# A change to a kernel

A Trainium2 kernel in Tile. Each change is traced through the code before it is run; then its result is given, and at the end why.

## The inputs

From the reference program:

~~~python
D_MODEL = 1024
BATCH = 1
SEQ = 1024
DEPTH = 1
CHUNK = 64
N_MIXERS = 3
N_LAYERS_A = len(range(0, DEPTH, N_MIXERS))
N_LAYERS_B = len(range(1, DEPTH, N_MIXERS))
N_LAYERS_C = len(range(2, DEPTH, N_MIXERS))
RMS_EPS = 1e-6
D_FF = 4 * D_MODEL
CONV_W = 4
GDN_DK = 128
GDN_DV = 128
GDN_HEADS = D_MODEL // GDN_DK
GDN_QK = GDN_HEADS * GDN_DK
GDN_V = GDN_HEADS * GDN_DV
GDN_CONV_CH = 2 * GDN_QK + GDN_V
GDN_IN = GDN_CONV_CH + GDN_V + 2 * GDN_HEADS
S5_GROUP = 16
S5_GROUPS = D_MODEL // S5_GROUP
S5_STATE = 64
M2_INNER = 2 * D_MODEL
M2_HEAD_DIM = 64
M2_HEADS = M2_INNER // M2_HEAD_DIM
M2_GROUPS = 8
M2_HPG = M2_HEADS // M2_GROUPS
M2_STATE = 128
M2_BC = M2_GROUPS * M2_STATE
M2_CONV_CH = M2_INNER + 2 * M2_BC
M2_IN = M2_INNER + M2_CONV_CH + M2_HEADS
kernel_name = "hybrid_gdn_s5_ssd_trunk"
~~~

The reference program's inputs, by name, type and shape:

~~~text
x: float32 [1, 1024, 1024]
norm_mix_g: float32 [1, 1024]
norm_mlp_g: float32 [1, 1024]
mlp_w1: float32 [1, 1024, 4096]
mlp_w2: float32 [1, 4096, 1024]
gdn_w_in: float32 [1, 1024, 4112]
gdn_conv_w: float32 [1, 4, 3072]
gdn_a_log: float32 [1, 8]
gdn_dt_bias: float32 [1, 8]
gdn_o_norm_g: float32 [1, 128]
gdn_w_out: float32 [1, 1024, 1024]
s5_w_in: float32 [0, 1024, 1024]
s5_lam_re: float32 [0, 64, 64]
s5_lam_im: float32 [0, 64, 64]
s5_log_dt: float32 [0, 64]
s5_b_re: float32 [0, 64, 64, 16]
s5_b_im: float32 [0, 64, 64, 16]
s5_c_re: float32 [0, 64, 16, 64]
s5_c_im: float32 [0, 64, 16, 64]
s5_d: float32 [0, 1024]
s5_w_out: float32 [0, 1024, 2048]
m2_w_in: float32 [0, 1024, 6176]
m2_conv_w: float32 [0, 4, 4096]
m2_conv_b: float32 [0, 4096]
m2_dt_bias: float32 [0, 32]
m2_a_log: float32 [0, 32]
m2_d: float32 [0, 32]
m2_norm_g: float32 [0, 2048]
m2_w_out: float32 [0, 2048, 1024]
final_norm_g: float32 [1024]
~~~

## The kernel

This version passes the check below. Lines that stand in the diff are not repeated here, as marked.

~~~python
from contextlib import ExitStack
import concourse.bass as bass
import concourse.tile as tile
from concourse import mybir
from concourse.masks import make_identity
from concourse._compat import with_exitstack
F32 = mybir.dt.float32
F32R = mybir.dt.float32r
AF = mybir.ActivationFunctionType
ALU = mybir.AluOpType
P = 128
T = 1024
D = 1024
KT = D // P
NT = T // P
H = 8
# ... lines 17 to 22 stand in the diff
    tc: tile.TileContext,
    x, g_mix, g_mlp, w1, w2, w_in, conv_w, a_log, dt_bias, g_o, w_out, g_fin,
    out,
):
    nc = tc.nc
    MUL, ADD, SUB = ALU.mult, ALU.add, ALU.subtract
    x = x[0]
    out = out[0]
    w_in = w_in[0]
    w_out = w_out[0]
# ... lines 33 to 39 stand in the diff
    def ps_gemm(name):
        return ps.tile([P, T], F32, tag="gemm", name=name, bufs=2)
    def ps_tp(name):
        return ps.tile([P, 512], F32, tag="tp", name=name, bufs=2)
    ident = const.tile([P, P], F32, tag="ident", name="ident")
# ... lines 45 to 51 stand in the diff
    gm = const.tile([P, H, NT], F32, tag="gm", name="gm")
    grow_d = dram.tile([H, T], F32, tag="grow_d", name="grow_d")
    def rsqrt_pool(dst, src, n):
        nc.gpsimd.tensor_tensor(out=dst, in0=src, in1=mhalf[:, :n], op=ALU.pow)
    def split(h_ap, l_ap, src, eng):
        if eng == "act":
            nc.scalar.copy(h_ap, src)
        elif eng == "pool":
            nc.gpsimd.tensor_scalar(out=h_ap, in0=src, scalar1=1.0, scalar2=1.0, op0=MUL, op1=MUL)
# ... lines 61 to 82 stand in the diff
        rsqrt_pool(ss[:, 1:2], ss[:, 0:1], 1)
        nc.vector.scalar_tensor_tensor(out=hs, in0=src, scalar=ss[:, 1:2], in1=g_bc, op0=MUL, op1=MUL)
        for q in range(2):
            tp = ps_tp(f"tpn_{name}_{q}")
            for j in range(4):
                kt = 4 * q + j
                nc.tensor.transpose(tp[:, j * P : j * P + P], hs[:, kt * P : kt * P + P], ident)
            dh = dstT[:, 0, 4 * q : 4 * q + 4, t * P : t * P + P]
            dl = dstT[:, 1, 4 * q : 4 * q + 4, t * P : t * P + P]
            tv = tp.rearrange("p (j m) -> p j m", m=P)
            nc.scalar.copy(dh, tv)
            nc.vector.tensor_tensor(out=dl, in0=tv, in1=dh.bitcast(F32), op=SUB)
# ... lines 95 to 112 stand in the diff
        nc.sync.dma_start(nea, a_log.partition_broadcast(P))
        nc.scalar.activation(nea, nea, AF.Exp)
        rab = sp.tile([P, KT, 16], F32, tag="rab", name="rab")
        nc.sync.dma_start(rab, w_in[:, 4096:4112].rearrange("(kt p) m -> p kt m", p=P))
        wab = sp.tile([P, KT, 32], F32R, tag="wab", name="wab")
        split(wab[:, :, 0:16], wab[:, :, 16:32], rab, "dve")
        pab = ps_gemm("pab")
        for half in range(2):
            o = pab[0:32, half * 512 : half * 512 + 512]
            for kt in range(KT):
                for hl in range(2):
                    nc.tensor.matmul(o, wab[:, kt, :], xT[:, hl, kt, half * 512 : half * 512 + 512],
                                     start=(kt == 0 and hl == 0), stop=(kt == KT - 1 and hl == 1))
        abT = sp.tile([32, T], F32, tag="abT", name="abT")
        nc.scalar.copy(abT, pab[0:32, :])
        tab = ps_tp("tab")
        for t in range(NT):
            nc.tensor.transpose(tab[:, t * 32 : t * 32 + 32], abT[:, t * P : t * P + P], ident[0:32, 0:32])
        ab2 = sp.tile([P, NT, 32], F32, tag="ab2", name="ab2")
        nc.scalar.copy(ab2.rearrange("p t c -> p (t c)"), tab[:, 0 : NT * 32])
        tt = sp.tile([P, NT, 16], F32, tag="tt", name="tt")
        nc.vector.tensor_tensor(out=tt, in0=ab2[:, :, 0:16], in1=ab2[:, :, 16:32], op=ADD)
        nc.vector.tensor_tensor(out=tt[:, :, 0:8], in0=tt[:, :, 0:8],
                                in1=dtb.unsqueeze(1).broadcast_to([P, NT, H]), op=ADD)
        nc.vector.tensor_scalar(out=tt[:, :, 8:16], in0=tt[:, :, 8:16], scalar1=-1.0, scalar2=0.0, op0=MUL, op1=ADD)
        ea = sp.tile([P, NT, 16], F32, tag="ea", name="ea")
        ua = sp.tile([P, NT, 16], F32, tag="ua", name="ua")
        la = sp.tile([P, NT, 16], F32, tag="la", name="la")
        ra = sp.tile([P, NT, 16], F32, tag="ra", name="ra")
        nc.vector.tensor_scalar(out=ea, in0=tt, scalar1=-1.0, scalar2=0.0, op0=MUL, op1=ADD)
        nc.vector.tensor_tensor(out=ea, in0=ea, in1=tt, op=ALU.max)
        nc.scalar.activation(ea, ea, AF.Exp, scale=-1.0)
        nc.vector.tensor_scalar(out=ua, in0=ea, scalar1=1.0, scalar2=0.0, op0=ADD, op1=ADD)
        nc.scalar.activation(la, ua, AF.Ln)
        nc.vector.scalar_tensor_tensor(out=ea, in0=ua, scalar=-1.0, in1=ea, op0=ADD, op1=SUB)
        nc.vector.reciprocal(ra, ua)
        nc.vector.tensor_tensor(out=ea, in0=ea, in1=ra, op=MUL)
        nc.vector.tensor_tensor(out=la, in0=la, in1=ea, op=SUB)
        nc.vector.scalar_tensor_tensor(out=la, in0=tt, scalar=0.0, in1=la, op0=ALU.max, op1=ADD)
        gg = sp.tile([P, H, NT], F32, tag="gg", name="gg")
        nc.vector.scalar_tensor_tensor(out=gg.rearrange("p h t -> p t h"), in0=la[:, :, 0:8], scalar=-1.0,
                                       in1=nea.unsqueeze(1).broadcast_to([P, NT, H]), op0=MUL, op1=MUL)
        up = sp.tile([P, P], F32, tag="up", name="up")
        nc.gpsimd.memset(up, 1.0)
        nc.gpsimd.affine_select(out=up, in_=up, pattern=[[1, P]], compare_op=ALU.is_ge, fill=0.0,
                                base=0, channel_multiplier=-1)
        nc.vector.tensor_scalar(out=up[0:64, :], in0=up[0:64, :], scalar1=-1.0, scalar2=0.0, op0=ADD, op1=ADD)
        lo = sp.tile([P, P], F32, tag="lo", name="lo")
        hi = sp.tile([P, P], F32, tag="hi", name="hi")
        nc.vector.memset(lo, 0.0)
        nc.vector.memset(hi, 0.0)
        nc.vector.memset(lo[0:64, :], 1.0)
        nc.vector.memset(hi[64:128, :], 1.0)
        pg = ps_tp("pg")
        gv = gg.rearrange("p h t -> p (h t)")
        for i, m in enumerate((up, lo, hi)):
            nc.tensor.matmul(pg[:, i * 64 : i * 64 + 64], m, gv, start=True, stop=True)
        gs = sp.tile([P, 3, 64], F32, tag="gs", name="gs")
        nc.vector.tensor_copy(gs.rearrange("p a b -> p (a b)"), pg[:, 0:192])
        nc.vector.tensor_copy(gm.rearrange("p h t -> p (h t)"), gs[:, 1])
        nc.vector.scalar_tensor_tensor(out=nb, in0=gs[:, 0].rearrange("p (h t) -> p h t", t=NT), scalar=-1.0,
                                       in1=la[:, :, 8:16].rearrange("p t h -> p h t"), op0=MUL, op1=SUB)
        nc.vector.tensor_tensor(out=kd.rearrange("p h t -> p (h t)"), in0=gs[:, 2],
                                in1=nb.rearrange("p h t -> p (h t)"), op=ADD)
        nc.scalar.activation(kd, kd, AF.Exp)
        nc.vector.tensor_tensor(out=cd.rearrange("p h t -> p (h t)"), in0=gs[:, 1], in1=gs[:, 2], op=ADD)
        nc.scalar.activation(cd, cd, AF.Exp)
        tg = ps_tp("tg")
        nc.tensor.transpose(tg[0:64, 0:P], gs[:, 0], ident)
        gT = sp.tile([64, P], F32, tag="gT", name="gT")
        nc.vector.tensor_copy(gT, tg[0:64, 0:P])
        nc.sync.dma_start(grow_d.rearrange("h (t i) -> (h t) i", i=P), gT)
    gdn = tc.tile_pool(name="gdn", bufs=1)
    gp = gdn.__enter__()
    def conv_silu(pt, ct, name):
        r = gp.tile([P, T], F32, tag="conv", name=f"conv_{name}", bufs=3)
        w = lambda i: pvec[:, i * 24 + ct : i * 24 + ct + 1]
        nc.scalar.activation(r, pt, AF.Copy, scale=w(3))
        for s in (1, 2, 3):
            nc.vector.scalar_tensor_tensor(out=r[:, s:], in0=pt[:, : T - s], scalar=w(3 - s), in1=r[:, s:],
                                           op0=MUL, op1=ADD)
        nc.scalar.activation(r, r, AF.Silu)
        return r
    def decay_rows(h, name):
        gbc = gp.tile([P, NT, P], F32, tag="gbc", name=f"gbc_{name}", bufs=1)
        nc.sync.dma_start(gbc.rearrange("p c i -> p (c i)"), grow_d[h].partition_broadcast(P))
        dm = gp.tile([P, NT, P], F32, tag="dm", name=f"dm_{name}", bufs=2)
        nc.gpsimd.affine_select(out=dm, in_=gbc, pattern=[[0, NT], [1, P]], compare_op=ALU.is_ge, fill=-1e30,
                                base=0, channel_multiplier=-1)
        for c in range(NT):
# ... lines 203 to 214 stand in the diff
            tp = ps_tp(f"tpk{h}_{q}")
            for j in range(4):
                c = 4 * q + j
                nc.tensor.transpose(tp[:, j * P : j * P + P], kc[:, c * P : c * P + P], ident)
            nc.scalar.copy(kn[:, 4 * q : 4 * q + 4, :].rearrange("p c d -> p (c d)"), tp)
        for c in range(NT):
            nc.scalar.activation(sq, kn[:, c, :], AF.Square, accum_out=ssk[:, 0, c : c + 1])
# ... lines 222 to 234 stand in the diff
                c = 4 * q + j
                nc.tensor.matmul(tp[:, j * P : j * P + P], kT[:, c, :], kT[:, c, :], start=True, stop=True)
            s = slice(4 * q, 4 * q + 4)
            nc.vector.tensor_tensor(out=X[:, s, :].rearrange("p c d -> p (c d)"), in0=tp,
                                    in1=dm[:, s, :].rearrange("p c d -> p (c d)"), op=MUL)
        nc.gpsimd.tensor_tensor(out=kn, in0=kn, in1=kd[:, h, :].unsqueeze(2).broadcast_to([P, NT, P]), op=MUL)
        return kT, kn, X
    def invert(p, Xs):
        ud = dram.tile([2, 4, NT, 32, 32], F32, tag="ud", name=f"ud{p}", bufs=2)
# ... lines 244 to 250 stand in the diff
                nc.sync.dma_start(ud[e, b].rearrange("c r i -> r c i"), Xs[e][r, :, r])
# ... lines 252 to 269 stand in the diff
            nc.vector.transpose(Y[32:64, :, 32:64], X[32:64, :, 32:64])
            nc.vector.transpose(Y[64:96, :, 0:32], X[64:96, :, 64:96])
            p1 = ps_tp(f"p1_{p}_{e}").rearrange("p (c a) -> p c a", a=64)
            for c in range(NT):
                for q in range(2):
                    a, b = 64 * q, 64 * q + 32
                    nc.tensor.matmul(p1[b : b + 32, c, 0:32], X[a : a + 32, c, b : b + 32], Y[a : a + 32, c, 0:32],
                                     start=True, stop=True)
            s1 = gp.tile([P, NT, 32], F32, tag="s1", name=f"s1_{p}_{e}", bufs=1)
            for q in range(2):
                b = 64 * q + 32
                nc.scalar.copy(s1[b : b + 32], p1[b : b + 32, :, 0:32])
            p2 = ps_tp(f"p2_{p}_{e}").rearrange("p (c a) -> p c a", a=64)
            for c in range(NT):
                for q in range(2):
                    a, b = 64 * q, 64 * q + 32
                    nc.tensor.matmul(p2[a : a + 32, c, 0:32], s1[b : b + 32, c, :], X[b : b + 32, c, b : b + 32],
                                     start=True, stop=True)
            for q in range(2):
                a, b = 64 * q, 64 * q + 32
                nc.scalar.activation(X[a : a + 32, :, b : b + 32], p2[a : a + 32, :, 0:32], AF.Copy, scale=-1.0)
            nc.vector.transpose(Y[32:64, :, 0:32], X[0:32, :, 32:64])
# ... lines 292 to 307 stand in the diff
        sq = gp.tile([P, P], F32, tag="sq", name=f"sqq{h}", bufs=1)
        for q in range(2):
            tp = ps_tp(f"tpq{h}_{q}")
            for j in range(4):
                c = 4 * q + j
                nc.tensor.transpose(tp[:, j * P : j * P + P], qc[:, c * P : c * P + P], ident)
            for j in range(4):
                c = 4 * q + j
                nc.scalar.activation(sq, tp[:, j * P : j * P + P], AF.Square, accum_out=ssq[:, c : c + 1])
        nc.vector.tensor_scalar(out=ssq, in0=ssq, scalar1=EPS, scalar2=EPS * P, op0=ADD, op1=MUL)
        for q in range(2):
            tp = ps_tp(f"tpqk{h}_{q}")
            for j in range(4):
                c = 4 * q + j
                nc.tensor.matmul(tp[:, j * P : j * P + P], kT[:, c, :], qc[:, c * P : c * P + P], start=True, stop=True)
            s = slice(4 * q, 4 * q + 4)
            nc.vector.tensor_tensor(out=A[:, s, :].rearrange("p c d -> p (c d)"), in0=tp,
                                    in1=A[:, s, :].rearrange("p c d -> p (c d)"), op=MUL)
        for c in range(NT):
            nc.scalar.activation(gbc[:, c, :], gbc[:, c, :], AF.Exp, bias=gm[:, h, c : c + 1])
        nc.vector.tensor_tensor(out=kT, in0=kT, in1=gbc, op=MUL)
        qv = qc.rearrange("p (c i) -> p c i", i=P)
# ... lines 330 to 338 stand in the diff
            tp = ps_tp(f"tpv{h}_{q}")
            for j in range(4):
                c = 4 * q + j
                nc.tensor.transpose(tp[:, j * P : j * P + P], vc[:, c * P : c * P + P], ident)
# ... lines 343 to 360 stand in the diff
                nc.tensor.matmul(ch[:, 0, :], kgT[:, c, :], S, start=True, stop=True)
                R = gp.tile([P, P], F32, tag="R", name=f"R{h}_{c}", bufs=2)
                nc.vector.tensor_tensor(out=R, in0=V[:, c, :], in1=ch[:, 0, :], op=SUB)
            nc.tensor.matmul(ch[:, 1, :], X[:, c, :], R, start=True, stop=True)
            y = gp.tile([P, P], F32, tag="y", name=f"y{h}_{c}", bufs=2)
# ... lines 366 to 372 stand in the diff
                    nc.vector.scalar_tensor_tensor(out=Sn, in0=S, scalar=cd[:, h, c : c + 1], in1=ch[:, 2, :],
                                                   op0=MUL, op1=ADD)
            if c > 0:
                nc.tensor.matmul(po, qd[:, c, :], S, start=True, stop=False)
            nc.tensor.matmul(po, A[:, c, :], y, start=(c == 0), stop=True)
            if c < NT - 1:
# ... lines 379 to 385 stand in the diff
            nc.scalar.activation(sq, on[:, j, :], AF.Square, accum_out=sso[:, 0, j : j + 1])
            if j == 3:
                nc.vector.scalar_tensor_tensor(out=sso[:, 0], in0=sso[:, 0], scalar=1.0 / P,
                                               in1=ssq[:, 4 * q : 4 * q + 4], op0=MUL, op1=ADD)
                rsqrt_pool(sso[:, 1], sso[:, 0], 4)
                nc.vector.tensor_tensor(out=on, in0=on, in1=sso[:, 1].unsqueeze(2).broadcast_to([P, 4, P]), op=MUL)
                tp = ps_tp(f"tpo{h}_{q}")
                for i in range(4):
                    nc.tensor.transpose(tp[:, i * P : i * P + P], on[:, i, :], ident)
                nc.vector.scalar_tensor_tensor(
# ... lines 396 to 473 stand in the diff
                    acc = oT[:, t, :]
                    y = mp.tile([P, D], F32, tag="y", name=f"y{t}", bufs=2)
                    ss = mp.tile([P, 2], F32, tag="ssf", name=f"ssf{t}", bufs=2)
                    nc.scalar.activation(y, acc, AF.Square, accum_out=ss[:, 0:1])
                    nc.vector.tensor_scalar(out=ss[:, 0:1], in0=ss[:, 0:1], scalar1=1.0 / D, scalar2=EPS,
                                            op0=MUL, op1=ADD)
                    rsqrt_pool(ss[:, 1:2], ss[:, 0:1], 1)
                    nc.vector.scalar_tensor_tensor(out=y, in0=acc, scalar=ss[:, 1:2], in1=gx, op0=MUL, op1=MUL)
                    nc.sync.dma_start(out[t * P : t * P + P, :], y)
_INS = [
    ("x", None), ("norm_mix_g", 0), ("norm_mlp_g", 0), ("mlp_w1", None), ("mlp_w2", None), ("gdn_w_in", None),
    ("gdn_conv_w", 0), ("gdn_a_log", 0), ("gdn_dt_bias", 0), ("gdn_o_norm_g", 0), ("gdn_w_out", None),
    ("final_norm_g", None),
]
def kernel(**inputs):
    import numpy as _np
    import concourse.bacc as _bacc
    import concourse.tile as _tile
    from concourse import mybir as _mybir
    from concourse.bass_utils import run_bass_kernel_spmd as _run
    nc = _bacc.Bacc("TRN2", target_bir_lowering=False, num_devices=1, dynamic_dma_scratch_size=1024)
    arrays, args = {}, []
    for name, layer in _INS:
        a = _np.ascontiguousarray(inputs[name])
        arrays[f"in_{name}_dram"] = a
        ap = nc.dram_tensor(f"in_{name}_dram", a.shape, _mybir.dt.from_np(a.dtype), kind="ExternalInput").ap()
        args.append(ap if layer is None else ap[layer])
    o = nc.dram_tensor("out_0_dram", (1, T, D), _mybir.dt.float32, kind="ExternalOutput").ap()
    with _tile.TileContext(nc) as tc:
        trunk_kernel(tc, *args, o)
    r = _run(nc, [arrays], core_ids=[0])
    return r.results[0]["out_0_dram"]
~~~

## The check

Each version is built for the chip and then run in the instruction-level simulator with its race detector on. The run must end, and the outputs must be finite and agree with the reference within bounds. A version can fail by a data race, a semaphore race, a deadlock, NaN or inf, wrong values, a read of memory that it has not written, or a refusal by the build. The simulator fills memory that was never written with NaN and refuses most reads of bytes that still belong to an earlier tile. Tile gives a tile its slot at its first write; tiles of one tag take their slots in the order in which the code first writes them, while other ready work may be reordered; a deadlock over slots is found when the kernel is built. The race detector takes semaphore waits and drains, with what follows from them, as order. Queue order serves between TensorE's matmuls and transposes, except in the row-tile case below; on another engine it does not order a compute instruction's write after an earlier compute instruction's read, whatever the distance. It also counts as data races, when nothing orders them, two engines on one PSUM bank and 32-partition quadrant, reads included; two matmuls from different row tiles of one tiling mode into one bank and quadrant; and two Pool instructions in which different Q7 cores both read or both write the same 16 partitions, the cores being counted from each operand's start partition. A wait on an engine's compute instruction covers its earlier compute instructions. Most reads of SBUF or PSUM bytes last written under another tensor's name are refused, padding included.

## Change 1, to the kernel above

~~~diff
--- before.py
+++ after.py
@@ -17,6 +17,9 @@
 FF = 4096
 NF = FF // P
 EPS = 1e-6
+INV_ENG = lambda nc: nc.gpsimd
+NW = 10
+NKK = 12
 @with_exitstack
 def trunk_kernel(
     ctx: ExitStack,
@@ -33,7 +36,7 @@
     w1 = w1[0]
     w2 = w2[0]
     const = ctx.enter_context(tc.tile_pool(name="const", bufs=1))
-    wpool = ctx.enter_context(tc.tile_pool(name="wpool", bufs=2))
+    wpool = ctx.enter_context(tc.tile_pool(name="wpool", bufs=1))
     big = ctx.enter_context(tc.tile_pool(name="big", bufs=1))
     ps = ctx.enter_context(tc.tile_pool(name="ps", bufs=1, space=bass.MemoryType.PSUM))
     dram = ctx.enter_context(tc.tile_pool(name="dram", bufs=1, space=bass.MemoryType.DRAM))
@@ -45,7 +48,7 @@
     make_identity(nc, ident)
     mhalf = const.tile([P, 8], F32, tag="mhalf", name="mhalf")
     nc.gpsimd.memset(mhalf, -0.5)
-    pvec = const.tile([P, 97], F32, tag="pvec", name="pvec")
+    pvec = const.tile([P, 105], F32, tag="pvec", name="pvec")
     nb = const.tile([P, H, NT], F32, tag="nb", name="nb")
     kd = const.tile([P, H, NT], F32, tag="kd", name="kd")
     cd = const.tile([P, H, NT], F32, tag="cd", name="cd")
@@ -61,22 +64,27 @@
         else:
             nc.vector.tensor_copy(h_ap, src)
         nc.vector.tensor_tensor(out=l_ap, in0=src, in1=h_ap.bitcast(F32), op=SUB)
+    def load_split(src, shape, name, eng, pool, tag, bufs):
+        raw = pool.tile(shape, F32, tag=tag, name=f"wr_{name}", bufs=bufs)
+        nc.sync.dma_start(raw, src)
+        hi = pool.tile(shape, F32R, tag=tag, name=f"wh_{name}", bufs=bufs)
+        lo = pool.tile(shape, F32R, tag=tag, name=f"wl_{name}", bufs=bufs)
+        split(hi, lo, raw, eng)
+        return hi, lo
     def load_wtile(w, c0, name, eng):
-        raw = wpool.tile([P, KT, P], F32, tag="raw", name=f"raw_{name}")
-        nc.sync.dma_start(raw, w[:, c0 : c0 + P].rearrange("(kt p) m -> p kt m", p=P))
-        hl = wpool.tile([P, 2, KT, P], F32R, tag="whl", name=f"whl_{name}")
-        split(hl[:, 0], hl[:, 1], raw, eng)
-        return hl
-    def gemm_T(pt, hl, act):
+        src = w[:, c0 : c0 + P].rearrange("(kt p) m -> p kt m", p=P)
+        return [load_split(src[:, i * 4 : i * 4 + 4, :], [P, 4, P], f"{name}_{i}", eng, wpool, "w", NW)
+                for i in range(2)]
+    def gemm_T(pt, w, act):
         for half in range(2):
             o = pt[:, half * 512 : half * 512 + 512]
+            s = slice(half * 512, half * 512 + 512)
             for kt in range(KT):
-                s = slice(half * 512, half * 512 + 512)
-                nc.tensor.matmul(o, hl[:, 0, kt, :], act[:, 0, kt, s], start=(kt == 0), stop=False)
-                nc.tensor.matmul(o, hl[:, 0, kt, :], act[:, 1, kt, s], start=False, stop=False)
-                nc.tensor.matmul(o, hl[:, 1, kt, :], act[:, 0, kt, s], start=False, stop=(kt == KT - 1))
-    def norm_to_T(src, t, g_bc, dstT, pool, name):
-        hs = pool.tile([P, D], F32, tag="hs", name=f"hs_{name}", bufs=3)
+                hi, lo = (a[:, kt % 4, :] for a in w[kt // 4])
+                nc.tensor.matmul(o, hi, act[:, 0, kt, s], start=(kt == 0), stop=False)
+                nc.tensor.matmul(o, hi, act[:, 1, kt, s], start=False, stop=False)
+                nc.tensor.matmul(o, lo, act[:, 0, kt, s], start=False, stop=(kt == KT - 1))
+    def norm_to_T(src, t, g_bc, dstT, pool, hs, name):
         ss = pool.tile([P, 2], F32, tag="ss", name=f"ss_{name}", bufs=3)
         nc.scalar.activation(hs, src, AF.Square, accum_out=ss[:, 0:1])
         nc.vector.tensor_scalar(out=ss[:, 0:1], in0=ss[:, 0:1], scalar1=1.0 / D, scalar2=EPS, op0=MUL, op1=ADD)
@@ -95,18 +103,43 @@
     xT = big.tile([P, 2, KT, T], F32R, tag="aT", name="xT")
     oT = big.tile([P, NT, D], F32, tag="oT", name="oT")
     with tc.tile_pool(name="setup", bufs=1) as sp:
-        gx = sp.tile([P, D], F32, tag="gx", name="gx")
-        nc.sync.dma_start(gx, g_mix.partition_broadcast(P))
+        xts = []
         for t in range(NT):
-            xt = sp.tile([P, D], F32, tag="xt", name=f"xt_{t}", bufs=4)
+            xt = sp.tile([P, D], F32, tag="xt", name=f"xt_{t}", bufs=NT)
             nc.sync.dma_start(xt, x[t * P : t * P + P, :])
-            norm_to_T(xt, t, gx, xT, sp, f"x{t}")
-        pv = sp.tile([97, P], F32, tag="pv", name="pv")
-        nc.sync.dma_start(pv[0:96, :], conv_w.rearrange("w (c p) -> (w c) p", p=P))
-        nc.sync.dma_start(pv[96:97, :], g_o.rearrange("(o p) -> o p", o=1))
-        tpv = ps_tp("tpv")
-        nc.tensor.transpose(tpv[:, 0:97], pv, ident[0:97, 0:97])
-        nc.vector.tensor_copy(pvec, tpv[:, 0:97])
+            xts.append(xt)
+            if t == 3:
+                pv = sp.tile([105, P], F32, tag="pv", name="pv")
+                nc.sync.dma_start(pv[0:96, :], conv_w.rearrange("w (c p) -> (w c) p", p=P))
+                nc.sync.dma_start(pv[96:97, :], g_o.rearrange("(o p) -> o p", o=1))
+                nc.sync.dma_start(pv[97:105, :], g_mix.rearrange("(o p) -> o p", p=P))
+                tpv = ps_tp("tpv")
+                nc.tensor.transpose(tpv[:, 0:105], pv, ident[0:105, 0:105])
+                nc.vector.tensor_copy(pvec, tpv[:, 0:105])
+        sx = sp.tile([P, 2, NT], F32, tag="sx", name="sx")
+        for g in range(2):
+            for t in range(4 * g, 4 * g + 4):
+                junk = sp.tile([P, D], F32, tag="junk", name=f"junk_{t}", bufs=4)
+                if t % 2 == 0:
+                    nc.scalar.activation(junk, xts[t], AF.Square, accum_out=sx[:, 0, t : t + 1])
+                else:
+                    nc.vector.scalar_tensor_tensor(out=junk, in0=xts[t], scalar=1.0, in1=xts[t], op0=MUL, op1=MUL,
+                                                   accum_out=sx[:, 0, t : t + 1])
+                nc.vector.tensor_scalar(out=sx[:, 0, t : t + 1], in0=sx[:, 0, t : t + 1], scalar1=1.0 / D, scalar2=EPS,
+                                        op0=MUL, op1=ADD)
+                rsqrt_pool(sx[:, 1, t : t + 1], sx[:, 0, t : t + 1], 1)
+                eng = nc.gpsimd if t % 2 == 0 else nc.vector
+                eng.tensor_scalar(out=xts[t], in0=xts[t], scalar1=sx[:, 1, t : t + 1], scalar2=1.0, op0=MUL, op1=MUL)
+            for kt in range(KT):
+                tag = ("tp", "ch")[kt % 2]
+                tp = ps.tile([P, 512], F32, tag=tag, name=f"tpx_{g}_{kt}", bufs=2)
+                for j in range(4):
+                    nc.tensor.transpose(tp[:, j * P : j * P + P], xts[4 * g + j][:, kt * P : kt * P + P], ident)
+                dh = xT[:, 0, kt, g * 512 : g * 512 + 512]
+                dl = xT[:, 1, kt, g * 512 : g * 512 + 512]
+                gk = pvec[:, 97 + kt : 98 + kt]
+                nc.scalar.activation(dh, tp, AF.Copy, scale=gk)
+                nc.vector.scalar_tensor_tensor(out=dl, in0=tp, scalar=gk, in1=dh.bitcast(F32), op0=MUL, op1=SUB)
         dtb = sp.tile([P, H], F32, tag="dtb", name="dtb")
         nea = sp.tile([P, H], F32, tag="nea", name="nea")
         nc.sync.dma_start(dtb, dt_bias.partition_broadcast(P))
@@ -203,12 +236,12 @@
             nc.scalar.activation(dm[:, c, :], dm[:, c, :], AF.Exp, bias=nb[:, h, c : c + 1])
         return gbc, dm
     def k_phase(h):
-        hl = load_wtile(w_in, 1024 + h * P, f"k{h}", "pool")
+        wt = load_wtile(w_in, 1024 + h * P, f"k{h}", "pool")
         pt = ps_gemm(f"pk{h}")
-        gemm_T(pt, hl, xT)
+        gemm_T(pt, wt, xT)
         kc = conv_silu(pt, 8 + h, f"k{h}")
         _, dm = decay_rows(h, f"k{h}")
-        kn = gp.tile([P, NT, P], F32, tag="kk", name=f"kn{h}", bufs=9)
+        kn = gp.tile([P, NT, P], F32, tag="kk", name=f"kn{h}", bufs=NKK)
         ssk = gp.tile([P, 2, NT], F32, tag="ssk", name=f"ssk{h}", bufs=2)
         sq = gp.tile([P, P], F32, tag="sq", name=f"sqk{h}", bufs=1)
         for q in range(2):
@@ -222,13 +255,13 @@
         nc.vector.tensor_scalar(out=ssk[:, 0], in0=ssk[:, 0], scalar1=EPS, scalar2=0.0, op0=ADD, op1=ADD)
         rsqrt_pool(ssk[:, 1], ssk[:, 0], NT)
         nc.vector.tensor_tensor(out=kn, in0=kn, in1=ssk[:, 1].unsqueeze(2).broadcast_to([P, NT, P]), op=MUL)
-        kT = gp.tile([P, NT, P], F32, tag="kk", name=f"kT{h}", bufs=9)
+        kT = gp.tile([P, NT, P], F32, tag="kk", name=f"kT{h}", bufs=NKK)
         for q in range(2):
             tp = ps_tp(f"tpkT{h}_{q}")
             for j in range(4):
                 nc.tensor.transpose(tp[:, j * P : j * P + P], kn[:, 4 * q + j, :], ident)
             nc.scalar.copy(kT[:, 4 * q : 4 * q + 4, :].rearrange("p c d -> p (c d)"), tp)
-        X = gp.tile([P, NT, P], F32, tag="kk", name=f"X{h}", bufs=9)
+        X = gp.tile([P, NT, P], F32, tag="kk", name=f"X{h}", bufs=NKK)
         for q in range(2):
             tp = ps_tp(f"tpkk{h}_{q}")
             for j in range(4):
@@ -244,7 +277,7 @@
         wd = dram.tile([2, 4, NT, 32, 32], F32, tag="wd", name=f"wd{p}", bufs=2)
         us = gp.tile([64, 32, 32], F32, tag="us", name=f"us{p}", bufs=1)
         ws = gp.tile([64, 32, 32], F32, tag="ws", name=f"ws{p}", bufs=1)
-        tm = gp.tile([64, 256], F32, tag="tm", name=f"tm{p}", bufs=1)
+        tm = gp.tile([P, NT * 32], F32, tag="s1", name=f"tm{p}", bufs=1)[0:64]
         for e in range(2):
             for b in range(4):
                 r = slice(32 * b, 32 * b + 32)
@@ -252,18 +285,19 @@
         nc.sync.dma_start(us, ud.rearrange("e b c r i -> (e b c) r i"))
         nc.gpsimd.memset(ws, 0.0)
         nc.gpsimd.memset(ws.rearrange("p r i -> p (r i)")[:, bass.ds(0, 32, 33)], 1.0)
+        tv = tm.rearrange("p c a -> p (c a)") if len(tm.shape) == 3 else tm
         for m in range(31, 0, -1):
             n = 32 - m
-            t3 = tm[:, : m * n].rearrange("p (r i) -> p r i", i=n)
-            nc.vector.tensor_tensor(out=t3, in0=us[:, 0:m, m : m + 1].broadcast_to([64, m, n]),
-                                    in1=ws[:, m : m + 1, m:].broadcast_to([64, m, n]), op=MUL)
-            nc.vector.tensor_tensor(out=ws[:, 0:m, m:], in0=ws[:, 0:m, m:], in1=t3, op=SUB)
+            t3 = tv[:, : m * n].rearrange("p (r i) -> p r i", i=n)
+            INV_ENG(nc).tensor_tensor(out=t3, in0=us[:, 0:m, m : m + 1].broadcast_to([64, m, n]),
+                                      in1=ws[:, m : m + 1, m:].broadcast_to([64, m, n]), op=MUL)
+            INV_ENG(nc).tensor_tensor(out=ws[:, 0:m, m:], in0=ws[:, 0:m, m:], in1=t3, op=SUB)
         nc.sync.dma_start(wd.rearrange("e b c r i -> (e b c) r i"), ws)
         for e in range(2):
             X = Xs[e]
             for b in range(4):
                 r = slice(32 * b, 32 * b + 32)
-                nc.sync.dma_start(X[r, :, r], wd[e, b].rearrange("c r i -> r c i"))
+                back = nc.sync.dma_start(X[r, :, r], wd[e, b].rearrange("c r i -> r c i"))
             Y = gp.tile([P, NT, 64], F32, tag="Y", name=f"Y{p}_{e}", bufs=1)
             nc.gpsimd.memset(Y[0:32, :, 32:64], 0.0)
             nc.vector.transpose(Y[0:32, :, 0:32], X[0:32, :, 0:32])
@@ -292,16 +326,16 @@
             p3 = ps_tp(f"p3_{p}_{e}").rearrange("p (c a) -> p c a", a=64)
             for c in range(NT):
                 nc.tensor.matmul(p3[64:128, c, :], X[0:64, c, 64:128], Y[0:64, c, :], start=True, stop=True)
-            s3 = gp.tile([P, NT, 64], F32, tag="s3", name=f"s3_{p}_{e}", bufs=1)
-            nc.scalar.copy(s3[64:128], p3[64:128])
+            nc.scalar.copy(Y[64:128], p3[64:128])
             p4 = ps_tp(f"p4_{p}_{e}").rearrange("p (c a) -> p c a", a=64)
             for c in range(NT):
-                nc.tensor.matmul(p4[0:64, c, :], s3[64:128, c, :], X[64:128, c, 64:128], start=True, stop=True)
+                nc.tensor.matmul(p4[0:64, c, :], Y[64:128, c, :], X[64:128, c, 64:128], start=True, stop=True)
             nc.scalar.activation(X[0:64, :, 64:128], p4[0:64], AF.Copy, scale=-1.0)
+        return back
     def q_phase(h, kT):
-        hl = load_wtile(w_in, h * P, f"q{h}", "pool")
+        wt = load_wtile(w_in, h * P, f"q{h}", "pool")
         pt = ps_gemm(f"pq{h}")
-        gemm_T(pt, hl, xT)
+        gemm_T(pt, wt, xT)
         qc = conv_silu(pt, h, f"q{h}")
         gbc, A = decay_rows(h, f"q{h}")
         ssq = gp.tile([P, NT], F32, tag="ssq", name=f"ssq{h}", bufs=2)
@@ -330,9 +364,9 @@
         nc.vector.tensor_tensor(out=qv, in0=qv, in1=gbc, op=MUL)
         return qv, A, ssq
     def v_phase(h):
-        hl = load_wtile(w_in, 2048 + h * P, f"v{h}", "pool")
+        wt = load_wtile(w_in, 2048 + h * P, f"v{h}", "pool")
         pt = ps_gemm(f"pv{h}")
-        gemm_T(pt, hl, xT)
+        gemm_T(pt, wt, xT)
         vc = conv_silu(pt, 16 + h, f"v{h}")
         V = gp.tile([P, NT, P], F32, tag="V", name=f"V{h}", bufs=2)
         for q in range(2):
@@ -343,18 +377,18 @@
             nc.scalar.copy(V[:, 4 * q : 4 * q + 4, :].rearrange("p c d -> p (c d)"), tp)
         return V
     def g_phase(h):
-        hl = load_wtile(w_in, 3072 + h * P, f"g{h}", "pool")
+        wt = load_wtile(w_in, 3072 + h * P, f"g{h}", "pool")
         pt = ps_gemm(f"pg{h}")
-        gemm_T(pt, hl, xT)
-        sg = gp.tile([P, T], F32, tag="sg", name=f"sg{h}", bufs=1)
+        gemm_T(pt, wt, xT)
+        sg = gp.tile([P, T], F32, tag="sg" if h < H - 1 else "us", name=f"sg{h}", bufs=1)
         nc.scalar.activation(sg, pt, AF.Silu)
         return sg
     def scan(h, kgT, kdec, X, qd, A, V, ssq, sg):
         S = None
         on = None
         for c in range(NT):
-            ch = ps.tile([P, 3, P], F32, tag="ch", name=f"ch{h}_{c}", bufs=1)
-            po = ps.tile([P, P], F32, tag="po", name=f"po{h}_{c}", bufs=1)
+            ch = ps.tile([P, 4, P], F32, tag="ch", name=f"ch{h}_{c}", bufs=2)
+            po = ch[:, 3, :]
             if c == 0:
                 R = V[:, 0, :]
             else:
@@ -366,7 +400,7 @@
             nc.scalar.copy(y, ch[:, 1, :])
             if c < NT - 1:
                 nc.tensor.matmul(ch[:, 2, :], kdec[:, c, :], y, start=True, stop=True)
-                Sn = gp.tile([P, P], F32, tag="S", name=f"S{h}_{c}", bufs=3)
+                Sn = gp.tile([P, P], F32, tag="S", name=f"S{h}_{c}", bufs=4)
                 if c == 0:
                     nc.vector.tensor_copy(Sn, ch[:, 2, :])
                 else:
@@ -379,7 +413,7 @@
                 S = Sn
             j, q = c % 4, c // 4
             if j == 0:
-                on = gp.tile([P, 4, P], F32, tag="on", name=f"on{h}_{q}", bufs=1)
+                on = gp.tile([P, 4, P], F32, tag="on", name=f"on{h}_{q}", bufs=2)
                 sso = gp.tile([P, 2, 4], F32, tag="sso", name=f"sso{h}_{q}", bufs=2)
             nc.scalar.copy(on[:, j, :], po)
             sq = gp.tile([P, P], F32, tag="sq", name=f"sqo{h}_{c}", bufs=1)
@@ -396,78 +430,92 @@
                     out=oT[:, 4 * q : 4 * q + 4, h * P : h * P + P], in0=tp.rearrange("p (t m) -> p t m", m=P),
                     scalar=pvec[:, 96:97], in1=sg[:, q * 512 : q * 512 + 512].rearrange("p (t m) -> p t m", m=P),
                     op0=MUL, op1=MUL)
-    for p in range(H // 2):
-        ks = [k_phase(2 * p + e) for e in range(2)]
-        invert(p, [k[2] for k in ks])
-        for e in range(2):
-            h = 2 * p + e
-            kT, kn, X = ks[e]
-            qd, A, ssq = q_phase(h, kT)
-            V = v_phase(h)
-            sg = g_phase(h)
-            scan(h, kT, kn, X, qd, A, V, ssq, sg)
+            yield
+    ks = {0: k_phase(0), 1: k_phase(1)}
+    invert(0, [ks[0][2], ks[1][2]])
+    for h in range(H - 2):
+        ks[h + 2] = k_phase(h + 2)
+        if h % 2 == 1:
+            last = invert((h + 1) // 2, [ks[h + 1][2], ks[h + 2][2]])
+        kT, kn, X = ks.pop(h)
+        qd, A, ssq = q_phase(h, kT)
+        V = v_phase(h)
+        sg = g_phase(h)
+        for _ in scan(h, kT, kn, X, qd, A, V, ssq, sg):
+            pass
+    scans = []
+    qv = {}
+    for h in (H - 2, H - 1):
+        qd, A, ssq = q_phase(h, ks[h][0])
+        qv[h] = (qd, A, v_phase(h), ssq)
+    for h in (H - 2, H - 1):
+        scans.append(scan(h, *ks[h], *qv[h], g_phase(h)))
+    for _ in zip(*scans):
+        pass
+    hT = big.tile([P, 2, KT, T], F32R, tag="aT", name="hT")
+    gx = gp.tile([P, D], F32, tag="gbc", name="gx2", bufs=1)
+    nc.sync.dma_start(gx, g_mlp.partition_broadcast(P))
+    def load_wo(k, tag, bufs):
+        return load_split(w_out[k * P : k * P + P, :], [P, D], f"o{k}", "act", gp, tag, bufs)
+    with tc.issue_after(last.ins):
+        wo = [load_wo(k, "kk", NKK) for k in range(6)]
+    for t in range(NT):
+        ov = oT[:, t, :].rearrange("p (k m) -> p k m", m=P)
+        oh = []
+        for i in range(2):
+            oh.append([wpool.tile([P, 4, P], F32R, tag="w", name=f"oh{t}_{i}_{j}", bufs=NW) for j in range(2)])
+            split(*oh[i], ov[:, 4 * i : 4 * i + 4, :], "act")
+        acc = oT[:, t, :]
+        res = nc.sync.dma_start(acc, x[t * P : t * P + P, :])
+        if t == 0:
+            with tc.issue_after(res.ins):
+                wo += [load_wo(6, "conv", 3), load_wo(7, "V", 2)]
+        pt = ps_gemm(f"pm{t}")
+        for n in range(2):
+            o = pt[:, n * 512 : n * 512 + 512]
+            s = slice(n * 512, n * 512 + 512)
+            for k in range(KT):
+                nc.tensor.matmul(o, oh[k // 4][0][:, k % 4, :], wo[k][0][:, s], start=(k == 0), stop=False)
+                nc.tensor.matmul(o, oh[k // 4][0][:, k % 4, :], wo[k][1][:, s], start=False, stop=False)
+                nc.tensor.matmul(o, oh[k // 4][1][:, k % 4, :], wo[k][0][:, s], start=False, stop=(k == KT - 1))
+        nc.vector.tensor_tensor(out=acc, in0=acc, in1=pt, op=ADD)
+        hs = gp.tile([P, D], F32, tag="dm", name=f"hs{t}", bufs=2)
+        norm_to_T(acc, t, gx, hT, gp, hs, f"h{t}")
     gdn.__exit__(None, None, None)
-    hT = big.tile([P, 2, KT, T], F32R, tag="aT", name="hT")
-    with tc.tile_pool(name="proj", bufs=1) as pp:
-        gx = pp.tile([P, D], F32, tag="gx2", name="gx2")
-        nc.sync.dma_start(gx, g_mlp.partition_broadcast(P))
-        wo = []
-        for k in range(KT):
-            raw = wpool.tile([P, D], F32, tag="raw", name=f"raw_o{k}")
-            nc.sync.dma_start(raw, w_out[k * P : k * P + P, :])
-            hl = pp.tile([P, 2, D], F32R, tag="wo", name=f"wo{k}", bufs=KT)
-            split(hl[:, 0], hl[:, 1], raw, "act")
-            wo.append(hl)
-        for t in range(NT):
-            oh = pp.tile([P, 2, KT, P], F32R, tag="oh", name=f"oh{t}", bufs=2)
-            ov = oT[:, t, :].rearrange("p (k m) -> p k m", m=P)
-            split(oh[:, 0], oh[:, 1], ov, "act")
-            acc = oT[:, t, :]
-            nc.sync.dma_start(acc, x[t * P : t * P + P, :])
-            pt = ps_gemm(f"pm{t}")
-            for n in range(2):
-                o = pt[:, n * 512 : n * 512 + 512]
-                s = slice(n * 512, n * 512 + 512)
-                for k in range(KT):
-                    nc.tensor.matmul(o, oh[:, 0, k, :], wo[k][:, 0, s], start=(k == 0), stop=False)
-                    nc.tensor.matmul(o, oh[:, 0, k, :], wo[k][:, 1, s], start=False, stop=False)
-                    nc.tensor.matmul(o, oh[:, 1, k, :], wo[k][:, 0, s], start=False, stop=(k == KT - 1))
-            nc.vector.tensor_tensor(out=acc, in0=acc, in1=pt, op=ADD)
-            norm_to_T(acc, t, gx, hT, pp, f"h{t}")
     B = 2
     with tc.tile_pool(name="mlp", bufs=1) as mp:
         gx = mp.tile([P, D], F32, tag="gx3", name="gx3")
         nc.sync.dma_start(gx, g_fin.partition_broadcast(P))
+        def hidden(f):
+            w = load_wtile(w1, f * P, f"w1_{f}", "act")
+            wt2 = load_split(w2[f * P : f * P + P, :], [P, D], f"w2_{f}", "pool", mp, "w2", 8)
+            pt = ps_gemm(f"pf{f}")
+            gemm_T(pt, w, hT)
+            hd = mp.tile([P, 2, T], F32R, tag="hid", name=f"hid{f}", bufs=4)
+            for half in range(2):
+                s = slice(half * 512, half * 512 + 512)
+                r = mp.tile([P, 512], F32, tag="r", name=f"r{f}_{half}", bufs=4)
+                nc.scalar.activation(r, pt[:, s], AF.Relu)
+                nc.vector.tensor_tensor(out=r, in0=r, in1=r, op=MUL)
+                split(hd[:, 0, s], hd[:, 1, s], r, "act")
+            return hd, wt2
+        ahead = [hidden(0)]
         for fb in range(NF // B):
-            hid, w2t = [], []
-            for b in range(B):
-                f = fb * B + b
-                hl = load_wtile(w1, f * P, f"w1_{f}", "act")
-                raw = mp.tile([P, D], F32, tag="raw2", name=f"raw2_{f}", bufs=2)
-                nc.sync.dma_start(raw, w2[f * P : f * P + P, :])
-                wl = mp.tile([P, 2, D], F32R, tag="w2hl", name=f"w2hl_{f}", bufs=3)
-                split(wl[:, 0], wl[:, 1], raw, "pool")
-                w2t.append(wl)
-                pt = ps_gemm(f"pf{f}")
-                gemm_T(pt, hl, hT)
-                hd = mp.tile([P, 2, T], F32R, tag="hid", name=f"hid{f}", bufs=4)
-                for half in range(2):
-                    s = slice(half * 512, half * 512 + 512)
-                    r = mp.tile([P, 512], F32, tag="r", name=f"r{f}_{half}", bufs=4)
-                    nc.scalar.activation(r, pt[:, s], AF.Relu)
-                    nc.vector.tensor_tensor(out=r, in0=r, in1=r, op=MUL)
-                    split(hd[:, 0, s], hd[:, 1, s], r, "act")
-                hid.append(hd)
+            while len(ahead) < B + 1 and fb * B + len(ahead) < NF:
+                ahead.append(hidden(fb * B + len(ahead)))
+            hid = [a[0] for a in ahead[:B]]
+            w2t = [a[1] for a in ahead[:B]]
+            del ahead[:B]
             for t in range(NT):
                 for n in range(2):
                     s = slice(n * 512, n * 512 + 512)
-                    tag = ("tp", "ch", "tp", "po")[(2 * t + n) % 4]
-                    p2 = ps.tile([P, 512], F32, tag=tag, name=f"p2_{fb}_{t}_{n}", bufs=2 if tag == "tp" else 1)
+                    tag = ("tp", "ch")[n]
+                    p2 = ps.tile([P, 512], F32, tag=tag, name=f"p2_{fb}_{t}_{n}", bufs=2)
                     for b in range(B):
                         m = slice(t * P, t * P + P)
-                        nc.tensor.matmul(p2, hid[b][:, 0, m], w2t[b][:, 0, s], start=(b == 0), stop=False)
-                        nc.tensor.matmul(p2, hid[b][:, 0, m], w2t[b][:, 1, s], start=False, stop=False)
-                        nc.tensor.matmul(p2, hid[b][:, 1, m], w2t[b][:, 0, s], start=False, stop=(b == B - 1))
+                        nc.tensor.matmul(p2, hid[b][:, 0, m], w2t[b][0][:, s], start=(b == 0), stop=False)
+                        nc.tensor.matmul(p2, hid[b][:, 0, m], w2t[b][1][:, s], start=False, stop=False)
+                        nc.tensor.matmul(p2, hid[b][:, 1, m], w2t[b][0][:, s], start=False, stop=(b == B - 1))
                     acc = oT[:, t, s]
                     nc.vector.tensor_tensor(out=acc, in0=acc, in1=p2, op=ADD)
                 if fb == NF // B - 1:
~~~

### Trace

1. The hunks in order.
- Constants `INV_ENG` (gpsimd), `NW = 10`, `NKK = 12`.
- Weights become 2 KiB tiles under tag "w".
- `pvec` widens to 105 columns.
- `load_split` puts raw, hi and lo under one tag; `gemm_T` indexes `w[kt // 4]`; `hs` is passed in.
- Setup: eight resident `xt`, `g_mix` through `pvec[:, 97:105]`, transposes into "tp" and "ch".
- `kn`, `kT`, `X` under "kk" with 12 slots.
- `tm` moves to tag "s1" as `[P, 256][0:64]`; the inversion loop moves to Pool; `s3` is replaced by `Y[64:128]`.
- `sg7` takes tag "us"; `ch` becomes `[P, 4, P]` with bufs 2 and `po = ch[:, 3, :]`; "S" 4, "on" 2.
- `scan` yields; k phases run two heads ahead; heads 6 and 7 are zipped.
- The projection moves into `gp`, reusing "kk", "conv", "V", "gbc", "dm", "w".
- MLP lookahead, tag "w2" with 8 slots.

2. PSUM. "gemm" 2×2 banks, "tp" 2, "ch" 2×(4×128×4 = 2048 bytes, one bank): 8 banks, which fits. In `scan`, the group `matmul(po, qd, S, start=True)`, `matmul(po, A, y, start=False)` is written with no other start between its two members, and matmuls complete in program order. Slices 0 to 2 are single-matmul groups. Cross-engine pairs on one tile's bank are serialised by Tile.

3. Setup values. `pv[97+o]` holds `g_mix[o*128 + p]`, so after the transpose `pvec[p, 97+kt]` scales feature `kt*128+p`. For g=1, kt=7, `tp` holds tokens 512..1023 in order j=0..3, written to `xT[:, 0, 7, 512:1024]`. `pvec` is written at t == 3, before the first `gk` read. The layout agrees.

4. Pool inversion. The largest `m*n` is 16×16 = 256, equal to the 256 columns of `tm`. `us`, `ws`, `tv` all start at partition 0, so each core keeps its own 16 partitions. All three are SBUF. `tm` is last read at m=1, before `s1` is written under the same one-slot tag. `Y[64:128]` is overwritten after p2; p3 reads only `Y[0:64]`, and p4 pairs `Y[64:128]` with `X[64:128]`. Any use of `Y[64:96]` between lines 292 and the p3 loop is not printed.

5. `yield` sits in the `j == 3` block, so each scan yields twice. `zip` takes scan 6 to q=0, scan 7 to q=0, scan 6 to q=1, scan 7 to q=1, then stops; c=7 is the last trip, so all four `oT` writes are traced. While scan 7 runs its first half, scan 6 holds only `S6_3`; scan 7 needs two more of four "S" slots.

6. "kk" during the heads. At h=1, heads 1, 2, 3 hold 9 tiles; head 0's three may still be live: 12. Each k phase needs only a scan written earlier to free slots.

7. "kk" in the projection. Do `wo[0..5]` fit? Every `wo[k]` hi and lo is read by every t, so all twelve persist to t=7, and each load also takes a raw under the same tag. Write order is raw0, hi0, lo0, raw1, and so on; raw k is released after `l_ap = src - h_ap`. With heads 6 and 7 released, counting live tiles: after k=0, 2; after k=4, 10. For k=5: raw5 makes 11, hi5 makes 12. `wl_o5` needs a thirteenth slot. Raw5 is released only after the subtract that writes `wl_o5`, since that instruction reads it as `in0=src`. The other eleven tiles are released after the matmuls of t=7, and already at t=0 `matmul(o, oh[..][0], wo[5][1][:, s])` reads `wl_o5`. No slot frees on any schedule: a cycle over slots.

8. "V" in the projection. `load_wo(7, "V", 2)` asks for `wr_o7`, `wh_o7`, `wl_o7` with `bufs=2`. After V6 and V7 are released, raw takes one slot and hi the other. The subtract reads both and writes `wl_o7`, which needs a third. Raw cannot be released before that subtract runs. This is a second cycle, independent of step 7. `load_wo(6, "conv", 3)` has three slots for three tiles and completes once `qc6`, `qc7` are released by the scans.

9. "conv" in the tail. `qc6`, `vc6`, `qc7` take three slots; `vc7` takes the slot of `vc6` after its transposes into V6, which waits for V4's release by scan 4. "dm": A6 and A7 occupy both slots until their scans end, then `hs0` follows. "gbc": `gx2` comes after `gbc_q7`, whose last reader is in `q_phase`. `sg7` takes "us" after invert 3's last Pool read. These resolve.

10. "w" with 10 slots. One `load_wtile` writes 6 tiles, 4 persisting through its gemm; the next needs at most those 4 plus 5, and any shortfall clears when the earlier gemm ends. The `oh` tiles take 4 per t.

11. "w2" with 8 slots. For fb=0, f=0,1,2: two pairs (4) plus raw, hi, lo (3) give 7. For fb=1, f=2 is held; f=3 and f=4 wait at most for fb=0's matmuls, which depend only on f=0,1. "hid" holds 3 live of 4. No cycle arises from these counts.

12. SBUF per partition during `gp`, in bytes. `big`: 65536 + 32768 = 98304. "w": 20480. const: 512 + 32 + 448 + 4×256 = 2016. `gp`: kk 49152, conv 12288, gbc 4096, dm 8192, V 8192, sg 4096, us 4096, ws 4096, s1 1024, Y 2048, on 4096, S 2048, R 1024, y 1024, sq 512, ssk 128, ssq 64, sso 64, ss 96: 106336. Total 227136. The Trainium skill's page "SBUF — State Buffer" gives 224 KiB active, 229376 bytes; less `dynamic_dma_scratch_size=1024` leaves 228352. The margin is about 1 KiB, so the printed tiles fit. Setup adds about 59 KiB to 118 KiB, and the MLP pool 4+32+16×2+8+8 = 84 KiB, both inside.

13. Operand legality. `raw` is F32 filled from F32, so no cast on the sync queue; F32R tiles are written by engines. `nc.gpsimd.tensor_scalar` on `xts[t]` and `sx` touches SBUF only.

14. Weighing. Two slot cycles are certain on every schedule: `wl_o5` needing a thirteenth "kk" slot, and `wl_o7` needing a third "V" slot while raw and hi are both inputs of its first write. Either is found when the kernel is built, before any simulated race or value. A space refusal is possible only if padding exceeds the margin of about 1 KiB, and ranks below. The forecast is a deadlock over slots.

Verdict before the run: it deadlocks (chance of passing: 4 in 100).

### Result

The version deadlocked.

~~~text
DeadlockException: Deadlock detected!
Tile oh2_1_0_5739 (needed by I-5741, InstTensorCopy from kernel.py::61) is waiting for a slot of tag 'w' of pool 'wpool' (bufs=10); all of that tag's slots are held by oh0_0_0_5565, oh0_0_1_5566, oh0_1_0_5569, oh0_1_1_5570, oh1_0_0_5656, oh1_0_1_5657, oh1_1_0_5660, oh1_1_1_5661, oh2_0_0_5735, oh2_0_1_5736.
Tile pm2_5744 (needed by I-5745, InstMatmult from kernel.py::478) is waiting for a slot of tag 'gemm' of pool 'ps' (bufs=2); all of that tag's slots are held by pm0_5586, pm1_5665.
Tile wl_o7_5583 (needed by I-5585, InstTensorTensor from kernel.py::66) is waiting for a slot of tag 'V' of pool 'gdn' (bufs=2); all of that tag's slots are held by wh_o7_5582, wr_o7_5580.
Tile wl_o5_5562 (needed by I-5564, InstTensorTensor from kernel.py::66) is waiting for a slot of tag 'kk' of pool 'gdn' (bufs=12); all of that tag's slots are held by wh_o0_5531, wh_o1_5537, wh_o2_5543, wh_o3_5549, wh_o4_5555, wh_o5_5561, wl_o0_5532, wl_o1_5538, wl_o2_5544, wl_o3_5550, wl_o4_5556, wr_o5_5559.
If the tiles on a line above must be live at the same time, raise bufs= for their tag or give some of them another tag.
  line 550, in kernel: with _tile.TileContext(nc) as tc:
~~~

## Trying a fix

Steps 7 and 8 found both cycles: `wl_o5` is the thirteenth "kk" tile against 12 slots, `wl_o7` the third "V" tile against 2. The `oh2_1_0` and `pm2` lines only follow, behind stalled matmuls. The raws need another slot; "ws" is idle after inversion 3.

~~~diff
--- before.py
+++ after.py
@@ -65,6 +65,6 @@
             nc.vector.tensor_copy(h_ap, src)
         nc.vector.tensor_tensor(out=l_ap, in0=src, in1=h_ap.bitcast(F32), op=SUB)
-    def load_split(src, shape, name, eng, pool, tag, bufs):
-        raw = pool.tile(shape, F32, tag=tag, name=f"wr_{name}", bufs=bufs)
+    def load_split(src, shape, name, eng, pool, tag, bufs, rtag=None):
+        raw = pool.tile(shape, F32, tag=rtag or tag, name=f"wr_{name}", bufs=1 if rtag else bufs)
         nc.sync.dma_start(raw, src)
         hi = pool.tile(shape, F32R, tag=tag, name=f"wh_{name}", bufs=bufs)
@@ -457,5 +457,5 @@
     nc.sync.dma_start(gx, g_mlp.partition_broadcast(P))
     def load_wo(k, tag, bufs):
-        return load_split(w_out[k * P : k * P + P, :], [P, D], f"o{k}", "act", gp, tag, bufs)
+        return load_split(w_out[k * P : k * P + P, :], [P, D], f"o{k}", "act", gp, tag, bufs, "ws")
     with tc.issue_after(last.ins):
         wo = [load_wo(k, "kk", NKK) for k in range(6)]
~~~

Six pairs fill the 12 "kk" slots, one pair fills "V", and one uses two of three "conv" slots. Each raw leaves "ws" after its subtract, so the chain ends. A raw row is 4096 bytes, as `ws` is, so the space total stays. The MLP tags count out without a cycle. What remains is a value or race that the deadlock hid, chiefly in the new setup's `accum_out` on the vector engine and the Pool inversion. Chance of passing: 72 in 100.

The patched version passed the check.

The pass confirms that moving the eight projection raws to "ws" ends both cycles, and that the rest of the change gives right values in the simulator; it was not run on a chip. The patch cures the fault and keeps the change. One slot carries those raws in turn, so each raw's load waits for the subtract of the one before. `load_wtile` and `w2` still draw raw, hi and lo from one tag, and fit their 10 and 8 slots.

## Why change 1 failed

The rule comes from the check's statement: a tile takes its slot at its first write, so tiles that are live together must fit the `bufs` of their tag. A raw tile and both of its outputs are live at the subtract in `split`. Before the change raw had its own tag "raw" in `wpool`, and one tile `hl` of tag "wo", with `bufs=KT`, held both halves, so neither half waited for the slot of its own source.

On a chip. The build stops while the instructions are being ordered, so no program exists and nothing reaches a chip.

The trace in hindsight. Steps 7 and 8 decided it. Step 5 is false: `yield` is indented like `if j == 3:`, in the body of the loop over c, so each scan yields eight times and `zip` alternates heads 6 and 7 chunk by chunk. At most three of the four "S" slots must then be held at once, both "on" slots are used, and all `oT` writes are still traced. Step 12's setup figure is slightly low: the printed tiles come to about 61 KiB, still inside. The patched version leaves the slot totals as they were and builds, which settles the space doubt. Step 4 wrongly calls lines unprinted: those from 292 to the p3 loop stand in the diff, and none of them uses `Y[64:96]`. The patched version keeps `nc.scalar.copy(Y[64:128], p3[64:128])` and gives right values in the simulator. It also leaves the "w" and "w2" tags of steps 10 and 11 untouched, and no cycle appeared there.

To carry over. When a helper draws a staging tile and the tiles computed from it under one pool tag, count the last output, the staging tile and every other tile that cannot be released before that output is written against `bufs`, for every call site's tag.
